# A change to a kernel

A Trainium2 kernel in Tile for eight cores. Each change is traced through the code before it is run; then its result is given, and at the end why.

## The reference

~~~python
import jax, jax.numpy as jnp
from jax import lax
import numpy as np
D_MODEL = 1024
BATCH = 1
SEQ = 2048
DEPTH = 1
HEAD_DIM = 64
MIX_WIDTH = D_MODEL
FOURIER_WIDTH = MIX_WIDTH // 2
ATTN_WIDTH = MIX_WIDTH - FOURIER_WIDTH
N_FOURIER_GROUPS = FOURIER_WIDTH // HEAD_DIM
N_SLOTS = ATTN_WIDTH // HEAD_DIM
DILATED_CONFIGS = ((128, 1), (512, 4), (2048, 16))
N_CFG = len(DILATED_CONFIGS)
N_ATTN_HEADS = N_SLOTS * N_CFG
QKV_WIDTH = N_ATTN_HEADS * HEAD_DIM
IN_WIDTH = 2 * FOURIER_WIDTH + 3 * QKV_WIDTH + ATTN_WIDTH
SPLIT_POINTS = tuple(int(p) for p in np.cumsum([FOURIER_WIDTH, FOURIER_WIDTH, QKV_WIDTH, QKV_WIDTH, QKV_WIDTH]))
NORM_EPS = 1e-6
MASK_VALUE = -1e30
kernel_name = "hymba_fnet_longnet_encoder_block"
def alibi_slopes(n):
    return 2.0 ** (-8.0 * jnp.arange(1, n + 1, dtype=jnp.float32) / n)
def rms_norm(t, w):
    t32 = t.astype(jnp.float32)
    return t32 * lax.rsqrt(jnp.mean(t32 * t32, axis=-1, keepdims=True) + NORM_EPS) * w.astype(jnp.float32)
def dilated_window_attention(q, k, v, window, dilation, slopes):
    B, S, H, DH = q.shape
    radius = window // (2 * dilation)
    blk = radius
    L = S // dilation
    N = B * dilation
    nb = -(-L // blk)
    Lp = nb * blk
    def to_sub(t):
        return t.reshape(B, L, dilation, H, DH).transpose(0, 2, 1, 3, 4).reshape(N, L, H, DH)
    qs, ks, vs = to_sub(q), to_sub(k), to_sub(v)
    qb = jnp.pad(qs, ((0, 0), (0, Lp - L), (0, 0), (0, 0))).reshape(N, nb, blk, H, DH)
    pad_kv = ((0, 0), (blk, Lp - L + blk), (0, 0), (0, 0))
    kp = jnp.pad(ks, pad_kv).reshape(N, nb + 2, blk, H, DH)
    vp = jnp.pad(vs, pad_kv).reshape(N, nb + 2, blk, H, DH)
    kb = jnp.concatenate([kp[:, :-2], kp[:, 1:-1], kp[:, 2:]], axis=2)
    vb = jnp.concatenate([vp[:, :-2], vp[:, 1:-1], vp[:, 2:]], axis=2)
    scores = jnp.einsum('nbqhd,nbkhd->nbhqk', qb, kb)
    a = jnp.arange(blk)[:, None]
    c = jnp.arange(3 * blk)[None, :]
    rel = c - blk - a
    key_pos = jnp.arange(nb)[:, None, None] * blk - blk + c[None]
    valid = (jnp.abs(rel)[None] <= radius) & (key_pos >= 0) & (key_pos < L)
    dist = (jnp.abs(rel) * dilation).astype(jnp.float32)
    bias = -slopes[:, None, None] * dist[None]
    scores = jnp.where(valid[None, :, None], scores + bias[None, None], MASK_VALUE)
    m = jnp.max(scores, axis=-1, keepdims=True)
    p = jnp.exp(scores - m)
    s = jnp.sum(p, axis=-1, keepdims=True)
    o = jnp.einsum('nbhqk,nbkhd->nbqhd', p / s, vb)
    lse = (m + jnp.log(s))[..., 0].transpose(0, 1, 3, 2)
    o = o.reshape(N, Lp, H, DH)[:, :L].reshape(B, dilation, L, H, DH).transpose(0, 2, 1, 3, 4).reshape(B, S, H, DH)
    lse = lse.reshape(N, Lp, H)[:, :L].reshape(B, dilation, L, H).transpose(0, 2, 1, 3).reshape(B, S, H)
    return o, lse
def setup_float32(seed: int = 0) -> dict:
    key = jax.random.key(0)
    ks = jax.random.split(key, 7)
    x = jax.random.normal(ks[0], (BATCH, SEQ, D_MODEL), jnp.float32)
    norm_w = 1.0 + 0.02 * jax.random.normal(ks[1], (D_MODEL,), jnp.float32)
    w_in = jax.random.normal(ks[2], (D_MODEL, IN_WIDTH), jnp.float32) * D_MODEL ** -0.5
    q_norm_w = 1.0 + 0.02 * jax.random.normal(ks[3], (N_ATTN_HEADS, HEAD_DIM), jnp.float32)
    k_norm_w = 1.0 + 0.02 * jax.random.normal(ks[4], (N_ATTN_HEADS, HEAD_DIM), jnp.float32)
    w_fourier = jax.random.normal(ks[5], (N_FOURIER_GROUPS, HEAD_DIM, HEAD_DIM), jnp.float32) * HEAD_DIM ** -0.5
    w_out = jax.random.normal(ks[6], (MIX_WIDTH, D_MODEL), jnp.float32) * MIX_WIDTH ** -0.5
    return {"x": x, "norm_w": norm_w, "w_in": w_in, "q_norm_w": q_norm_w,
            "k_norm_w": k_norm_w, "w_fourier": w_fourier, "w_out": w_out}
def reference_float32(x, norm_w, w_in, q_norm_w, k_norm_w, w_fourier, w_out):
    B, S, _ = x.shape
    slopes = alibi_slopes(N_SLOTS)
    h = x.astype(jnp.float32)
    for _layer in range(DEPTH):
        hn = rms_norm(h, norm_w)
        proj = hn @ w_in.astype(jnp.float32)
        u_f, g_f, q, k, v, g_a = jnp.split(proj, SPLIT_POINTS, axis=-1)
        u_f = u_f.reshape(B, S, N_FOURIER_GROUPS, HEAD_DIM)
        f = jnp.fft.fft2(u_f, axes=(1, 3), norm="ortho").real.astype(jnp.float32)
        f = jnp.einsum('bsgc,gcd->bsgd', f, w_fourier.astype(jnp.float32)).reshape(B, S, FOURIER_WIDTH)
        y_f = f * jax.nn.silu(g_f)
        q = rms_norm(q.reshape(B, S, N_ATTN_HEADS, HEAD_DIM), q_norm_w) * HEAD_DIM ** -0.5
        k = rms_norm(k.reshape(B, S, N_ATTN_HEADS, HEAD_DIM), k_norm_w)
        v = v.reshape(B, S, N_ATTN_HEADS, HEAD_DIM)
        outs, lses = [], []
        for c, (window, dilation) in enumerate(DILATED_CONFIGS):
            sl = slice(c * N_SLOTS, (c + 1) * N_SLOTS)
            o_c, lse_c = dilated_window_attention(q[:, :, sl], k[:, :, sl], v[:, :, sl], window, dilation, slopes)
            outs.append(o_c)
            lses.append(lse_c)
        alpha = jax.nn.softmax(jnp.stack(lses, axis=0), axis=0)
        o = jnp.sum(alpha[..., None] * jnp.stack(outs, axis=0), axis=0).reshape(B, S, ATTN_WIDTH)
        y_a = o * jax.nn.silu(g_a)
        mixed = jnp.concatenate([y_f, y_a], axis=-1) @ w_out.astype(jnp.float32)
        h = h + mixed
    return h.astype(x.dtype)
_drawn_inputs = setup_float32
def setup_float32(seed=0):
    import zlib
    import numpy as np
    out = dict(_drawn_inputs(seed))
    spreads = {}
    factors = {'norm_w': 5.991, 'q_norm_w': 8.0, 'k_norm_w': 8.0}
    for name, (base, spread) in spreads.items():
        noise = np.random.default_rng([zlib.crc32(name.encode()), seed]).standard_normal(out[name].shape)
        drawn = base * np.exp(spread * noise) if base else spread * noise
        out[name] = __import__('jax').numpy.asarray(drawn.astype(out[name].dtype))
    for name, factor in factors.items():
        out[name] = (out[name] * factor).astype(out[name].dtype)
    return out
def setup_inputs():
    return {k: jnp.asarray(v).astype(jnp.bfloat16) for k, v in setup_float32(0).items()}
def reference(**inputs):
    out = reference_float32(**{k: v.astype(jnp.float32) for k, v in inputs.items()})
    return jax.tree.map(lambda v: v.astype(jnp.bfloat16), out)
~~~

## The kernel

This version passes the check below.

~~~python
import math
import ml_dtypes
import numpy as np
import concourse.bass as bass
from concourse import mybir
from concourse.libnrt import PhysicalAddress
from concourse.replica_groups import get_dma_mask_from_physical, logical_to_physical_core_id
BF = mybir.dt.bfloat16
FH = mybir.dt.float16
F32 = mybir.dt.float32
ACT = mybir.ActivationFunctionType
OP = mybir.AluOpType
GROUPS = [list(range(8))]
NEG = -1e30
def input_shard_spec():
    return {}
def _tables():
    p = np.arange(128)
    t = {}
    q = np.arange(128)[:, None]
    k = np.arange(256)[None, :] - 64
    rel = np.abs(k - q)
    bias = np.zeros((8, 128, 1664), np.float32)
    for s in range(8):
        for c, dil in enumerate((1, 4)):
            for v in range(3):
                b = np.where(rel <= 64, -(2.0 ** -(s + 1)) * dil * rel, NEG)
                if v == 1:
                    b[:, :64] = NEG
                if v == 2:
                    b[:, 192:] = NEG
                bias[s, :, c * 768 + v * 256:c * 768 + (v + 1) * 256] = b
        r3 = np.abs(q - np.arange(128)[None])
        bias[s, :, 1536:1664] = np.where(r3 <= 64, -(2.0 ** -(s + 1)) * 16 * r3, NEG)
    t["bias"] = bias
    cols = []
    at = {}
    def add(name, a):
        at[name] = (sum(c.shape[1] for c in cols), a.shape[1])
        cols.append(a.astype(np.float32))
    eye = np.eye(128)
    add("eye", eye)
    add("pair", ((p % 64)[:, None] == (p % 64)[None]) / 1024.0)
    add("ones", np.kron(np.eye(2), np.ones((64, 64))) / 64.0)
    add("f1m", (p // 16)[:, None] == np.arange(8)[None])
    add("f1r", (p % 16)[:, None] == np.arange(16)[None])
    add("f2m", (p // 4)[:, None] == np.arange(32)[None])
    add("f2r", (p % 4)[:, None] == np.arange(4)[None])
    add("b1m", (p % 8)[:, None] == np.arange(8)[None])
    add("b1r", (p // 8)[:, None] == np.arange(16)[None])
    add("b2m", (p % 32)[:, None] == np.arange(32)[None])
    add("b2r", (p // 32)[:, None] == np.arange(4)[None])
    kl, r = p // 16, p % 16
    k2, klc = p // 8, p % 8
    same = kl[:, None] == klc[None]
    ang = 2 * np.pi * r[:, None] * k2[None] / 16
    add("bc", np.cos(ang) * same)
    add("bs", np.sin(ang) * same)
    c64 = np.arange(64)
    a64 = 2 * np.pi * np.outer(c64, c64) / 64
    dd = np.zeros((128, 128))
    dd[:64, :64] = np.cos(a64)
    dd[:64, 64:] = -np.sin(a64)
    add("dd", dd)
    t["const"] = np.concatenate(cols, 1)
    t["at"] = at
    i = np.arange(128)
    ft = np.zeros((128, 16, 2, 128))
    for r_ in range(16):
        a = 2 * np.pi * ((16 * i + r_)[:, None] * i[None]) / 2048
        ft[:, r_, 0] = np.cos(a)
        ft[:, r_, 1] = np.sin(a)
    t["ft"] = ft
    return t
def kernel(tc, ins, outs):
    nc = tc.nc
    x = ins["x"][0]
    out = outs[0][0]
    w_in, w_out = ins["w_in"], ins["w_out"]
    T = _tables()
    bf = ml_dtypes.bfloat16
    d_bias = nc.inline_tensor(T["bias"].astype(bf), name="c_bias")
    d_const = nc.inline_tensor(T["const"].astype(bf), name="c_const")
    d_ft = nc.inline_tensor(T["ft"].astype(bf), name="c_ft")
    at = T["at"]
    ncst = T["const"].shape[1]
    d_turn = nc.dram_tensor("d_turn", [128, 16, 128], BF)
    d_v = nc.dram_tensor("d_v", [2560, 256], BF)
    with tc.sbuf_pool(name="sb", bufs=1) as sb, tc.sbuf_pool(name="wk", bufs=2) as wk, \
            tc.psum_pool(name="ps", bufs=3) as ps, tc.psum_pool(name="ps1", bufs=1) as ps1, \
            tc.psum_pool(name="ps2", bufs=2) as ps2:
        nc.scalar.add_instruction(mybir.InstLoadActFuncSet(
            name=nc.get_next_instruction_name(), engine=mybir.EngineType.Activation, act_func_set_id=6))
        pid = nc.sync.partition_id()
        def mm(*a, **k):
            tc.keep_in_program_order(nc.tensor.matmul(*a, **k))
        def tp(*a):
            tc.keep_in_program_order(nc.tensor.transpose(*a))
        xo = sb.tile([128, 4, 512], BF, name="xo")
        xv = x.rearrange("(j c i) (h f) -> c j h i f", j=4, c=8, h=2)
        def load_x(j):
            nc.sync.dma_start(out=xo[:, j, :], in_=xv[bass.ds(pid, 1), j].rearrange("a h i f -> (a h) i f"))
        cst = sb.tile([128, ncst], BF, name="cst")
        nc.scalar.dma_start(out=cst[:], in_=d_const[:, :])
        nwr = sb.tile([8, 128], BF, name="nwr")
        nc.scalar.dma_start(out=nwr[:], in_=ins["norm_w"].rearrange("(k p) -> k p", p=128))
        def C(name):
            a, n = at[name]
            return cst[:, a:a + n]
        eye = C("eye")
        def load_w(tile, slot, g):
            nc.sync.dma_start(
                out=tile[:, :, slot * 64:(slot + 1) * 64],
                in_=w_in.rearrange("(k p) f -> p k f", p=128)[:, :, bass.ds(pid * 64 + g * 512, 64)],
            )
        wt = {n: sb.tile([128, 8, 128], BF, name="w" + n) for n in "ABCG"}
        wv = sb.tile([128, 8, 256], BF, name="wv")
        bias = sb.tile([128, 1664], BF, name="bias")
        load_x(0)
        for i, g in enumerate((2, 3, 5, 6, 4, 7)):
            load_w(wt["ABC"[i // 2]], i % 2, g)
            if i in (1, 2, 3):
                load_x(i)
        hwr = sb.tile([1, 6, 64], BF, name="hwr")
        for i, n in enumerate(("q_norm_w", "k_norm_w")):
            nc.sync.dma_start(out=hwr[0:1, 3 * i:3 * i + 3, :], in_=ins[n].rearrange("(c s) d -> s c d", c=3)[bass.ds(pid, 1)])
        def load_rest(after):
            for t in (wv[0:1, 0, 0:256:64], bias[0:1, 0:1], wt["G"][0:1, 0, 0:128:64], ft[0:1, 0, 0, 0:1], wfg[0:1, 0:1], zero[0:1, 0, 0:1]):
                nc.vector.tensor_copy(out=t, in_=after.to_broadcast([1, t.shape[1]]))
            for a in (0, 2304):
                nc.sync.dma_start(out=d_v[a:a + 256, :].rearrange("(a p) c -> p a c", p=128), in_=zero[:])
            nc.sync.dma_start(out=bias[:], in_=d_bias[bass.ds(pid, 1), :, :].rearrange("a p f -> (a p) f"))
            for i, g in enumerate((8, 9, 10, 0)):
                load_w(wv, i, g)
            load_w(wt["G"], 0, 1)
            load_w(wt["G"], 1, 11)
            nc.sync.dma_start(out=ft[:], in_=d_ft[:, :, :, :])
            nc.sync.dma_start(out=wfg[:], in_=ins["w_fourier"][bass.ds(pid, 1), :, :].rearrange("a p f -> (a p) f"))
        wfg = sb.tile([64, 64], BF, name="wfg")
        zero = sb.tile([128, 2, 256], BF, name="zero")
        nc.gpsimd.memset(zero[:], 0.0)
        ft = sb.tile([128, 16, 2, 128], BF, name="ft", tag="t8")
        eps = sb.tile([128, 1], F32, name="eps")
        nc.vector.memset(eps[:], 1e-6)
        one = sb.tile([1, 1], BF, name="one")
        nc.vector.memset(one[:], 1.0)
        pw = ps1.tile([128, 8], F32, name="pw", tag="misc")
        mm(pw[:], lhsT=nwr[:], rhs=eye[0:8, 0:8], start=True, stop=True)
        nw = sb.tile([128, 8], F32, name="nw")
        nc.vector.tensor_copy(out=nw[:], in_=pw[:])
        hn = sb.tile([128, 4, 8, 512], FH, name="hn", tag="t32")
        pair = sb.tile([128, 128], F32, name="pair")
        nc.vector.tensor_copy(out=pair[:], in_=C("pair"))
        eyeh = sb.tile([128, 128], FH, name="eyeh")
        nc.vector.tensor_copy(out=eyeh[:], in_=eye)
        ss = sb.tile([128, 4], F32, name="ss")
        rs = sb.tile([128, 4], F32, name="rs")
        lnx = sb.tile([128, 4], F32, name="lnx")
        mine = sb.tile([128, 4, 8, 64], FH, name="mine", tag="t4a")
        with tc.collective(replica_groups=GROUPS, shared_outs=[hn[:]], sems=4) as cc:
            def pin(ins):
                tc.keep_in_program_order(ins)
            def square(j):
                sq = wk.tile([128, 512], F32, name="xsq", tag="wa")
                pin(nc.vector.tensor_tensor_reduce(
                    out=sq[:], in0=xo[:, j, :], in1=xo[:, j, :], scale=1.0, scalar=0.0, op0=OP.mult, op1=OP.add,
                    accum_out=ss[:, j:j + 1]))
            def normalise(j):
                pm = ps1.tile([128, 1], F32, name="pm", tag="misc")
                mm(pm[:], lhsT=pair[:], rhs=ss[:, j:j + 1], start=True, stop=True)
                nc.scalar.activation(out=lnx[:, j:j + 1], in_=pm[:], func=ACT.Ln, bias=eps[:, 0:1])
                nc.scalar.activation(out=rs[:, j:j + 1], in_=lnx[:, j:j + 1], func=ACT.Exp, scale=-0.5)
                xs = wk.tile([128, 512], FH, name="xs")
                pin(nc.vector.tensor_scalar(out=xs[:], in0=xo[:, j, :], scalar1=rs[:, j:j + 1], scalar2=None, op0=OP.mult))
                pt = ps.tile([128, 4, 128], FH, name="pt", tag="mm")
                for k in range(4):
                    tp(pt[:, k, :], xs[:, k * 128:(k + 1) * 128], eyeh[:])
                return pt
            def send(j, pt):
                pin(nc.vector.tensor_tensor(
                    out=mine[:, j].rearrange("p (h k) t -> p k h t", h=2), in0=pt[:].rearrange("p k (h t) -> p k h t", h=2),
                    in1=nw[:].rearrange("p (h k) -> p k h", h=2).unsqueeze(3).to_broadcast([128, 4, 2, 64]), op=OP.mult))
                inc = cc.remote_dma_broadcast_einops(
                    hn[:, j], mine[:, j].rearrange("p k t -> p (k t)"), remote_sem=cc.sems[j], repeat="R p f -> S p R f")
                cc.wait_inc(cc.sems[j], inc, acquire=[hn[:, j]])
            square(0)
            for j in range(4):
                pt = normalise(j)
                if j < 3:
                    square(j + 1)
                send(j, pt)
        load_rest(mine[0:1, 3, 0, 0:1])
        hw = sb.tile([128, 3], F32, name="hw")
        def head_weights():
            ph = ps1.tile([128, 3], F32, name="ph", tag="misc")
            for a in range(3):
                for h in range(2):
                    i = (0, 1, 3, 4, 2, 5)[2 * a + h]
                    mm(ph[h * 64:(h + 1) * 64, a:a + 1], lhsT=hwr[0:1, i, :], rhs=one[:], start=True, stop=True)
            nc.vector.tensor_copy(out=hw[:], in_=ph[:])
            nc.vector.tensor_scalar(out=hw[:, 0:1], in0=ph[:, 0:1], scalar1=0.125, scalar2=None, op0=OP.mult)
            nc.vector.tensor_scalar(out=hw[0:64, 2:3], in0=ph[0:64, 2:3], scalar1=0.125, scalar2=None, op0=OP.mult)
        def hview(j):
            return hn[:, j].rearrange("p c (k t) -> p c k t", k=8)
        nat = sb.tile([128, 8, 2048], FH, name="nat", tag="big")
        natv = nat[:].rearrange("p k (j c t) -> p j k c t", j=4, c=8)
        for j in range(4):
            nc.vector.tensor_copy(out=natv[:, j], in_=hview(j).rearrange("p c k t -> p k c t"))
        qk = sb.tile([128, 2048 + 2 * 2560 + 4096], FH, name="qk", tag="qk")
        q12 = qk[:, 0:2048]
        k1 = qk[:, 2048:4608]
        k2 = qk[:, 4608:7168]
        q3 = qk[:, 7168:9216]
        k3 = qk[:, 9216:11264]
        tc.keep_in_program_order(nc.gpsimd.memset(k1[64:128, :], 0.0))
        tc.keep_in_program_order(nc.gpsimd.memset(k2[0:64, :], 0.0))
        tc.keep_in_program_order(nc.gpsimd.memset(k3[64:128, :], 0.0))
        for k, lo in ((k1, 0), (k2, 64)):
            tc.keep_in_program_order(nc.gpsimd.memset(k[lo:lo + 64, 0:256], 0.0))
            tc.keep_in_program_order(nc.gpsimd.memset(k[lo:lo + 64, 2304:2560], 0.0))
        P1 = sb.tile([128, 16, 256], BF, name="P1")
        P2 = sb.tile([128, 16, 256], BF, name="P2")
        P3 = sb.tile([128, 16, 128], BF, name="P3")
        nm = sb.tile([128, 48], F32, name="nm")
        mb = sb.tile([128, 48], BF, name="mb")
        def soft(P, col, nk, bias_at, pS, idx):
            S = wk.tile([128, 256], F32, name="S", tag="S", bufs=4)
            nc.vector.tensor_tensor_reduce(
                out=S[:, 0:nk], in0=pS[:, 0:nk], in1=bias[:, bias_at:bias_at + nk], scale=-1.0, scalar=3e38,
                op0=OP.add, op1=OP.min, accum_out=nm[:, col:col + 1])
            nc.scalar.activation(out=P[:, idx, :], in_=S[:, 0:nk], func=ACT.Exp, scale=-1.0, bias=nm[:, col:col + 1])
        def att1(b):
            pS = ps2.tile([128, 256], F32, name="pS", tag="S")
            mm(pS[:], lhsT=q12[:, b * 128:(b + 1) * 128], rhs=k1[:, 192 + b * 128:448 + b * 128], start=True, stop=True)
            soft(P1, b, 256, {0: 256, 15: 512}.get(b, 0), pS, b)
        def att2(j, r4):
            pS = ps2.tile([128, 256], F32, name="pS", tag="S")
            q0 = j * 512 + r4
            mm(pS[:], lhsT=q12[:, q0:q0 + 509:4], rhs=k2[:, q0:q0 + 1021:4], start=True, stop=True)
            soft(P2, 16 + j * 4 + r4, 256, 768 + {0: 256, 3: 512}.get(j, 0), pS, j * 4 + r4)
        def att3(r):
            pS = ps2.tile([128, 256], F32, name="pS", tag="S")
            mm(pS[:, 0:128], lhsT=q3[:, r::16], rhs=k3[:, r::16], start=True, stop=True)
            soft(P3, 32 + r, 128, 1536, pS, r)
        def proj(wn, j, mid=None):
            pp = ps.tile([128, 512], F32, name="pp", tag="mm")
            for k in range(8):
                if k == 6 and mid:
                    mid()
                mm(pp[:], lhsT=wt[wn][:, k, :], rhs=hview(j)[:, :, k, :], start=(k == 0), stop=(k == 7))
            return pp
        ones_b = C("ones")
        def finish(j, a, pp, sq):
            pn = ps1.tile([128, 512], F32, name="pn", tag="misc")
            mm(pn[:], lhsT=ones_b, rhs=sq[:], start=True, stop=True)
            ln = wk.tile([128, 512], F32, name="ln", tag="wb")
            nc.scalar.activation(out=ln[:], in_=pn[:], func=ACT.Ln, bias=eps[:, 0:1])
            rr = wk.tile([128, 512], F32, name="rr", tag="wc")
            nc.scalar.activation(out=rr[:], in_=ln[:], func=ACT.Exp, scale=-0.5)
            t0 = j * 512
            parts = [
                [(q12[:, t0:t0 + 512], 0, 128)],
                [(k1[0:64, 256 + t0:768 + t0], 0, 64), (k2[64:128, 256 + t0:768 + t0], 64, 128)],
                [(q3[:, t0:t0 + 512], 0, 128), (k3[0:64, t0:t0 + 512], 64, 128)],
            ][a]
            for dst, lo, hi in parts:
                nc.vector.scalar_tensor_tensor(
                    out=dst, in0=pp[lo:hi, :], scalar=hw[lo:hi, a:a + 1], in1=rr[lo:hi, :], op0=OP.mult, op1=OP.mult)
        todo = []
        def score():
            if todo:
                f, *args = todo.pop(0)
                f(*args)
        prev = []
        def last():
            while prev:
                finish(*prev.pop(0))
        V1 = sb.tile([128, 17, 128], BF, name="V1")
        V2 = sb.tile([128, 20, 128], BF, name="V2")
        V3 = sb.tile([128, 16, 128], BF, name="V3")
        U = sb.tile([128, 16, 64], BF, name="U")
        for v in (V1, V2, V3):
            tc.keep_in_program_order(nc.gpsimd.memset(v[:, :, 0:64], 1.0))
        VS = sb.tile([128, 16, 256], BF, name="VS", tag="vs")
        pv = None
        def value(i, slots):
            nonlocal pv
            if i % 2 == 0:
                pv = ps2.tile([128, 2, 256], F32, name="pv", tag="O")
            for k in range(8):
                if k == 3:
                    last()
                if k in slots:
                    score()
                mm(pv[:, i % 2, :], lhsT=nat[:, k, i * 128:i * 128 + 128], rhs=wv[:, k, :], start=(k == 0), stop=(k == 7))
            if i % 2:
                nc.vector.tensor_copy(out=VS[:, i - 1:i + 1, :], in_=pv[:])
            if i % 4 == 3:
                t0 = 256 + (i // 4) * 512
                nc.sync.dma_start(out=d_v[t0:t0 + 512, :].rearrange("(b p) c -> p b c", p=128), in_=VS[:, i - 3:i + 1, :])
        for j in range(4):
            for a, wn in enumerate("ABC"):
                pp = proj(wn, j, last if j == 0 else score)
                sq = wk.tile([128, 512], BF, name="sq")
                nc.scalar.activation(out=sq[:], in_=pp[:], func=ACT.Square)
                prev.append((j, a, pp, sq))
                if j == 0 and a == 0:
                    head_weights()
                if j:
                    value(4 * (j - 1) + a, (6,))
            if j:
                value(4 * j - 1, (3, 6))
            todo += [(att1, b) for b in range(4 * j - 1, 4 * j + 3) if b >= 0]
            if j:
                todo += [(att2, j - 1, r4) for r4 in range(4)]
        todo += [(att1, 15)] + [(att2, 3, r4) for r4 in range(4)] + [(att3, r) for r in range(16)]
        for i in range(12, 16):
            value(i, (2, 4, 6))
        d_mid = d_v[256:2304, :].rearrange("(p r) c -> p r c", r=16)
        nc.sync.dma_start(out=U[:], in_=d_mid[:, :, 192:256])
        nc.sync.dma_start(out=V1[:, :, 64:128], in_=d_v[192:2368, 0:64].rearrange("(b p) c -> p b c", p=128))
        for j in range(5):
            nc.sync.dma_start(out=V2[:, j * 4:j * 4 + 4, 64:128], in_=d_v[j * 512:j * 512 + 512, 64:128].rearrange("(p r) c -> p r c", r=4))
        nc.sync.dma_start(out=V3[:, :, 64:128], in_=d_mid[:, :, 128:192])
        wo = sb.tile([128, 8, 1024], BF, name="wo", tag="qk")
        wov = w_out.rearrange("(s g d) f -> s d g f", s=2, d=64)
        for s in range(2):
            tc.keep_in_program_order(nc.sync.dma_start(out=wo[s * 64:(s + 1) * 64, :, :], in_=wov[s]))
        sg = sb.tile([128, 4, 512], BF, name="sg")
        gh = sb.tile([128, 4, 512], BF, name="gh")
        def gate(j, slots=()):
            pp = ps.tile([128, 512], F32, name="pp", tag="mm")
            for k in range(8):
                if k in slots:
                    score()
                mm(pp[:], lhsT=wt["G"][:, k, :], rhs=hview(j)[:, :, k, :], start=(k == 0), stop=(k == 7))
            nc.vector.tensor_copy(out=gh[:, j, :], in_=pp[:])
        def silu(j):
            e1 = wk.tile([128, 512], F32, name="e1", tag="wa")
            nc.scalar.activation(out=e1[:], in_=gh[:, j, :], func=ACT.Exp, scale=-1.0)
            e2 = wk.tile([128, 512], F32, name="e2", tag="wb")
            nc.scalar.activation(out=e2[:], in_=e1[:], func=ACT.Ln, bias=1.0)
            e3 = wk.tile([128, 512], F32, name="e3", tag="wc")
            nc.scalar.activation(out=e3[:], in_=e2[:], func=ACT.Exp, scale=-1.0)
            nc.gpsimd.tensor_tensor(out=sg[:, j, :], in0=gh[:, j, :], in1=e3[:], op=OP.mult)
        gate(0, (0, 1, 3, 4, 6, 7))
        gate(1, (0, 1, 3, 4, 6, 7))
        nc.vector.tensor_scalar(out=mb[:, 0:32], in0=nm[:, 0:32], scalar1=-1.0, scalar2=None, op0=OP.mult)
        l1 = sb.tile([128, 16, 8], BF, name="l1")
        nc.vector.tensor_tensor(
            out=l1[:], in0=mb[:, 0:16].unsqueeze(2).to_broadcast([128, 16, 8]),
            in1=C("f1m").unsqueeze(1).to_broadcast([128, 16, 8]), op=OP.mult)
        l2 = sb.tile([128, 4, 4, 32], BF, name="l2")
        for r4 in range(4):
            nc.vector.tensor_tensor(
                out=l2[:, r4], in0=mb[:, 16 + r4:32:4].unsqueeze(2).to_broadcast([128, 4, 32]),
                in1=C("f2m").unsqueeze(1).to_broadcast([128, 4, 32]), op=OP.mult)
        pl = ps1.tile([128, 2, 16], F32, name="pl", tag="misc")
        mm(pl[:, 0, :], lhsT=l1[:].rearrange("p b i -> p (b i)"), rhs=C("f1r"), start=True, stop=False, skip_group_check=True)
        for r4 in range(4):
            mm(pl[:, 1, r4::4], lhsT=l2[:, r4].rearrange("p j i -> p (j i)"), rhs=C("f2r"), start=False, stop=(r4 == 3), skip_group_check=True)
        while todo:
            score()
        nc.vector.tensor_scalar(out=mb[:, 32:48], in0=nm[:, 32:48], scalar1=-1.0, scalar2=None, op0=OP.mult)
        mt = sb.tile([128, 16], F32, name="mt")
        nc.vector.tensor_tensor(out=mt[:], in0=pl[:, 0, :], in1=mb[:, 32:48], op=OP.max)
        M = sb.tile([128, 16], BF, name="M")
        nc.vector.tensor_tensor(out=M[:], in0=pl[:, 1, :], in1=mt[:], op=OP.max)
        b1 = sb.tile([128, 8, 16], BF, name="b1")
        nc.vector.tensor_tensor(
            out=b1[:], in0=M[:].unsqueeze(1).to_broadcast([128, 8, 16]),
            in1=C("b1m").unsqueeze(2).to_broadcast([128, 8, 16]), op=OP.mult)
        b2 = sb.tile([128, 4, 32, 4], BF, name="b2")
        for r4 in range(4):
            nc.vector.tensor_tensor(
                out=b2[:, r4], in0=M[:, r4::4].unsqueeze(1).to_broadcast([128, 32, 4]),
                in1=C("b2m").unsqueeze(2).to_broadcast([128, 32, 4]), op=OP.mult)
        G = sb.tile([128, 16, 128], BF, name="G", tag="t4b")
        def fourier1(g):
            pg = ps.tile([128, 4, 2, 64], F32, name="pg", tag="mm")
            for b in range(4):
                r = g * 4 + b
                for z in range(2):
                    mm(pg[:, b, z, :], lhsT=ft[:, r, z, :], rhs=U[:, r, :], start=True, stop=True)
            e = nc.scalar.copy if g % 2 else nc.vector.tensor_copy
            e(out=G[:, g * 4:(g + 1) * 4, :], in_=pg[:].rearrange("p b z c -> p b (z c)"))
            if g % 2:
                nc.sync.dma_start(out=d_turn[:, g * 4 - 4:g * 4 + 4, :], in_=G[:, g * 4 - 4:g * 4 + 4, :])
        pwm = ps1.tile([128, 64], F32, name="pwm", tag="misc")
        mm(pwm[:], lhsT=C("dd")[0:64, :], rhs=wfg[:], start=True, stop=True)
        wm = sb.tile([128, 64], BF, name="wm")
        nc.vector.tensor_scalar(out=wm[:], in0=pwm[:], scalar1=1.0 / math.sqrt(2048 * 64), scalar2=None, op0=OP.mult)
        for g in range(4):
            fourier1(g)
        GT = sb.tile([128, 16, 192], BF, name="GT", tag="t6")
        d_kl = d_turn.rearrange("(kh kl) r c -> (kl r) kh c", kl=8)
        for h in range(2):
            nc.sync.dma_start(out=GT[:, h * 8:h * 8 + 8, 64:192], in_=d_kl[:, h * 8:h * 8 + 8, :])
        gate(2)
        pb = ps1.tile([128, 2, 16], F32, name="pb", tag="misc")
        mm(pb[:, 0, :], lhsT=b1[:].rearrange("p i r -> p (i r)"), rhs=C("b1r"), start=True, stop=False, skip_group_check=True)
        for r4 in range(4):
            mm(pb[:, 1, r4::4], lhsT=b2[:, r4].rearrange("p i q -> p (i q)"), rhs=C("b2r"), start=False, stop=(r4 == 3), skip_group_check=True)
        dm = sb.tile([128, 48], F32, name="dm")
        nc.vector.scalar_tensor_tensor(
            out=dm[:, 0:32], in0=nm[:, 0:32], scalar=-1.0, in1=pb[:].rearrange("p a b -> p (a b)"), op0=OP.mult, op1=OP.subtract)
        nc.vector.scalar_tensor_tensor(
            out=dm[:, 32:48], in0=nm[:, 32:48], scalar=-1.0, in1=M[:], op0=OP.mult, op1=OP.subtract)
        wc = sb.tile([128, 48], F32, name="wc")
        nc.scalar.activation(out=wc[:], in_=dm[:], func=ACT.Exp)
        gate(3)
        def scale(P, i, col, eng):
            w = wc[:, col:col + 1]
            if eng == "A":
                nc.scalar.activation(out=P[:, i, :], in_=P[:, i, :], func=ACT.Copy, scale=w)
            else:
                e = nc.vector if eng == "D" else nc.gpsimd
                e.tensor_scalar(out=P[:, i, :], in0=P[:, i, :], scalar1=w, scalar2=None, op0=OP.mult)
        for i in range(16):
            scale(P3, i, 32 + i, "D")
        for i in range(16):
            scale(P1, i, i, "D")
            scale(P2, i, 16 + i, "AAGAGAAG"[i % 8])
        PT = sb.tile([128, 80, 128], BF, name="PT", tag="big")
        P1T = PT[:, 0:32].rearrange("p (b h) q -> p b h q", h=2)
        P2T = PT[:, 32:64].rearrange("p (b h) q -> p b h q", h=2)
        P3T = PT[:, 64:80]
        n = nb = 0
        def evac(dst, src):
            nonlocal n
            n += 1
            if n % 2:
                nc.vector.tensor_copy(out=dst, in_=src)
            else:
                nc.scalar.copy(out=dst, in_=src)
        def bank(shape):
            nonlocal nb
            nb += 1
            return ps2.tile(shape, BF, name="pT", tag="SO"[nb % 2])
        def trans3(g):
            pt = bank([128, 8, 128])
            for b in range(8):
                tp(pt[:, b, :], P3[:, g * 8 + b, :], eye)
            evac(P3T[:, g * 8:(g + 1) * 8, :], pt[:])
        def trans(g):
            for P, PTx in ((P1, P1T), (P2, P2T)):
                pt = bank([128, 4, 2, 128])
                for b in range(4):
                    for h in range(2):
                        tp(pt[:, b, h, :], P[:, g * 4 + b, h * 128:(h + 1) * 128], eye)
                evac(PTx[:, g * 4:(g + 1) * 4], pt[:])
        for j in range(4):
            silu(j)
        trans3(0)
        trans3(1)
        nc.vector.tensor_scalar(out=GT[:, :, 0:64], in0=GT[:, :, 128:192], scalar1=-1.0, scalar2=None, op0=OP.mult)
        for g in range(4):
            trans(g)
        PQ = sb.tile([128, 2048], BF, name="PQ", tag="t4b")
        for be in range(4):
            pq = ps.tile([128, 512], F32, name="pq", tag="mm")
            pqv = pq[:].rearrange("p (k2 h kl) -> p k2 h kl", k2=16, h=4)
            for h in range(4):
                kh = 4 * be + h
                for z, (lo, tab) in enumerate(((64, "bc"), (0, "bs"))):
                    mm(pqv[:, :, h, :], lhsT=GT[:, kh, lo:lo + 128], rhs=C(tab).rearrange("p (k2 kl) -> p k2 kl", k2=16),
                                     start=(h == 0 and z == 0), stop=(h == 3 and z == 1), skip_group_check=True)
            nc.vector.tensor_copy(out=PQ[:].rearrange("p (k2 g f) -> p g k2 f", k2=16, g=4)[:, be], in_=pq[:].rearrange("p (k2 f) -> p k2 f", k2=16))
        y = sb.tile([128, 4, 512], BF, name="y", tag="vs")
        for j in range(4):
            pf = ps.tile([64, 512], F32, name="pf", tag="mm")
            mm(pf[:], lhsT=wm[:], rhs=PQ[:, j * 512:(j + 1) * 512], start=True, stop=True)
            nc.vector.tensor_tensor(out=y[0:64, j, :], in0=pf[:], in1=sg[0:64, j, :], op=OP.mult)
        yg = sb.tile([128, 4, 8, 64], BF, name="yg", tag="t8")
        fin = sb.tile([128, 4, 512], BF, name="fin", tag="t4a")
        allo = sb.tile([128, 4, 8, 512], BF, name="allo", tag="t32")
        outv = out.rearrange("(j c i) f -> j i c f", j=4, c=8)
        with tc.collective(replica_groups=GROUPS, shared_outs=[yg[:], allo[:]], sems=8) as cc:
            def pv(j):
                po = ps2.tile([128, 512], F32, name="po", tag="O")
                ops = []
                for r in range(16):
                    ops.append((po[:, r::16], V3[:, r, :], P3T[:, r, j * 32:(j + 1) * 32]))
                for b in range(4):
                    for h in range(2):
                        ops.append((po[:, b * 128:(b + 1) * 128], V1[:, 4 * j + b + h, :], P1T[:, 4 * j + b, h, :]))
                for r4 in range(4):
                    for h in range(2):
                        ops.append((po[:, r4::4], V2[:, (j + h) * 4 + r4, :], P2T[:, 4 * j + r4, h, :]))
                for i, (o_, l_, r_) in enumerate(ops):
                    mm(o_, lhsT=l_, rhs=r_, start=(i == 0), stop=(i == len(ops) - 1), skip_group_check=True)
                ld = wk.tile([64, 512], F32, name="ld", tag="wb")
                nc.scalar.activation(out=ld[:], in_=po[0:64, :], func=ACT.Ln)
                rd = wk.tile([128, 512], F32, name="rd", tag="wc")
                nc.scalar.activation(out=rd[64:128, :], in_=ld[:], func=ACT.Exp, scale=-1.0)
                ya = wk.tile([128, 512], F32, name="ya", tag="wa")
                nc.vector.tensor_tensor(out=ya[64:128, :], in0=po[64:128, :], in1=rd[64:128, :], op=OP.mult)
                nc.vector.tensor_tensor(out=y[64:128, j, :], in0=ya[64:128, :], in1=sg[64:128, j, :], op=OP.mult)
                inc = cc.remote_dma_broadcast_einops(
                    yg[:, j], y[:, j, :].rearrange("p (c t) -> p c t", c=8), remote_sem=cc.sems[j], rearrange="R p S f -> S p R f")
                cc.wait_inc(cc.sems[j], inc, acquire=[yg[:, j]])
            def project(j):
                pr = ps.tile([128, 512], F32, name="pr", tag="mm")
                for R in range(8):
                    for h in range(2):
                        mm(pr[h * 64:(h + 1) * 64, :], lhsT=yg[:, j, R, :], rhs=wo[:, R, h * 512:(h + 1) * 512],
                                         start=(R == 0), stop=(R == 7), skip_group_check=True)
                nc.vector.tensor_tensor(out=fin[:, j, :], in0=pr[:], in1=xo[:, j, :], op=OP.add)
                for arm in tc.SwitchCoreId([mybir.EngineType.Pool]):
                    base = arm.logical - arm.logical % 8
                    rank = arm.logical % 8
                    phys = [logical_to_physical_core_id(base + r, arm.node_id_4) for r in range(8)]
                    root = PhysicalAddress.from_phys(phys[0], node_id=arm.node_id_4)
                    if rank:
                        cc.remote_dma(
                            allo[:, j, rank, :], fin[:, j, :], remote_sem=cc.sems[4 + j], pid=root.pnc, routing_id=root.rid,
                            dma_engine_mask=get_dma_mask_from_physical(phys[rank], phys[0]))
                    else:
                        n = sum(get_dma_mask_from_physical(p_, phys[0]).bit_count() for p_ in phys[1:])
                        cc.wait_inc(cc.sems[4 + j], n, acquire=[allo[:, j]])
            for step in (pv, 0), (pv, 1), (pv, 2), (project, 0), (pv, 3), (project, 1), (project, 2), (project, 3):
                step[0](step[1])
        with tc.If(pid == 0):
            for j in range(4):
                for h in range(2):
                    nc.sync.dma_start(out=outv[j, :, 0, h * 512:(h + 1) * 512], in_=fin[h * 64:(h + 1) * 64, j, :])
                    nc.sync.dma_start(out=outv[j, :, 1:8, h * 512:(h + 1) * 512], in_=allo[h * 64:(h + 1) * 64, j, 1:8])
~~~

## The check

Each version is built for the chip and then run in the instruction-level simulator with its race detector on. The run must end, and the outputs must be finite and agree with the reference within bounds. A version can fail by a data race, a semaphore race, a deadlock, NaN or inf, wrong values, a read of memory that it has not written, or a refusal by the build. The simulator fills memory that was never written with NaN and refuses most reads of bytes that still belong to an earlier tile. Tile gives a tile its slot at its first write; tiles of one tag take their slots in the order in which the code first writes them, while other ready work may be reordered; a deadlock over slots is found when the kernel is built.

## Change 1, to the kernel above

~~~diff
--- before.py
+++ after.py
@@ -298,34 +298,29 @@
             if i % 4 == 3:
                 t0 = 256 + (i // 4) * 512
                 nc.sync.dma_start(out=d_v[t0:t0 + 512, :].rearrange("(b p) c -> p b c", p=128), in_=VS[:, i - 3:i + 1, :])
+        def mid():
+            last()
+            score()
         for j in range(4):
             for a, wn in enumerate("ABC"):
-                pp = proj(wn, j, last if j == 0 else score)
+                pp = proj(wn, j, mid)
                 sq = wk.tile([128, 512], BF, name="sq")
                 nc.scalar.activation(out=sq[:], in_=pp[:], func=ACT.Square)
                 prev.append((j, a, pp, sq))
                 if j == 0 and a == 0:
                     head_weights()
-                if j:
-                    value(4 * (j - 1) + a, (6,))
-            if j:
-                value(4 * j - 1, (3, 6))
             todo += [(att1, b) for b in range(4 * j - 1, 4 * j + 3) if b >= 0]
             if j:
                 todo += [(att2, j - 1, r4) for r4 in range(4)]
         todo += [(att1, 15)] + [(att2, 3, r4) for r4 in range(4)] + [(att3, r) for r in range(16)]
-        for i in range(12, 16):
-            value(i, (2, 4, 6))
+        for i in range(16):
+            value(i, (2, 4, 6) if i % 2 else (4, 6))
         d_mid = d_v[256:2304, :].rearrange("(p r) c -> p r c", r=16)
         nc.sync.dma_start(out=U[:], in_=d_mid[:, :, 192:256])
         nc.sync.dma_start(out=V1[:, :, 64:128], in_=d_v[192:2368, 0:64].rearrange("(b p) c -> p b c", p=128))
         for j in range(5):
             nc.sync.dma_start(out=V2[:, j * 4:j * 4 + 4, 64:128], in_=d_v[j * 512:j * 512 + 512, 64:128].rearrange("(p r) c -> p r c", r=4))
         nc.sync.dma_start(out=V3[:, :, 64:128], in_=d_mid[:, :, 128:192])
-        wo = sb.tile([128, 8, 1024], BF, name="wo", tag="qk")
-        wov = w_out.rearrange("(s g d) f -> s d g f", s=2, d=64)
-        for s in range(2):
-            tc.keep_in_program_order(nc.sync.dma_start(out=wo[s * 64:(s + 1) * 64, :, :], in_=wov[s]))
         sg = sb.tile([128, 4, 512], BF, name="sg")
         gh = sb.tile([128, 4, 512], BF, name="gh")
         def gate(j, slots=()):
@@ -343,8 +338,9 @@
             e3 = wk.tile([128, 512], F32, name="e3", tag="wc")
             nc.scalar.activation(out=e3[:], in_=e2[:], func=ACT.Exp, scale=-1.0)
             nc.gpsimd.tensor_tensor(out=sg[:, j, :], in0=gh[:, j, :], in1=e3[:], op=OP.mult)
-        gate(0, (0, 1, 3, 4, 6, 7))
-        gate(1, (0, 1, 3, 4, 6, 7))
+        while todo:
+            score()
+        gate(0)
         nc.vector.tensor_scalar(out=mb[:, 0:32], in0=nm[:, 0:32], scalar1=-1.0, scalar2=None, op0=OP.mult)
         l1 = sb.tile([128, 16, 8], BF, name="l1")
         nc.vector.tensor_tensor(
@@ -359,8 +355,6 @@
         mm(pl[:, 0, :], lhsT=l1[:].rearrange("p b i -> p (b i)"), rhs=C("f1r"), start=True, stop=False, skip_group_check=True)
         for r4 in range(4):
             mm(pl[:, 1, r4::4], lhsT=l2[:, r4].rearrange("p j i -> p (j i)"), rhs=C("f2r"), start=False, stop=(r4 == 3), skip_group_check=True)
-        while todo:
-            score()
         nc.vector.tensor_scalar(out=mb[:, 32:48], in0=nm[:, 32:48], scalar1=-1.0, scalar2=None, op0=OP.mult)
         mt = sb.tile([128, 16], F32, name="mt")
         nc.vector.tensor_tensor(out=mt[:], in0=pl[:, 0, :], in1=mb[:, 32:48], op=OP.max)
@@ -396,6 +390,64 @@
         d_kl = d_turn.rearrange("(kh kl) r c -> (kl r) kh c", kl=8)
         for h in range(2):
             nc.sync.dma_start(out=GT[:, h * 8:h * 8 + 8, 64:192], in_=d_kl[:, h * 8:h * 8 + 8, :])
+        pb = ps1.tile([128, 2, 16], F32, name="pb", tag="misc")
+        mm(pb[:, 0, :], lhsT=b1[:].rearrange("p i r -> p (i r)"), rhs=C("b1r"), start=True, stop=False, skip_group_check=True)
+        for r4 in range(4):
+            mm(pb[:, 1, r4::4], lhsT=b2[:, r4].rearrange("p i q -> p (i q)"), rhs=C("b2r"), start=False, stop=(r4 == 3), skip_group_check=True)
+        dm = sb.tile([128, 48], F32, name="dm")
+        nc.vector.scalar_tensor_tensor(
+            out=dm[:, 0:32], in0=nm[:, 0:32], scalar=-1.0, in1=pb[:].rearrange("p a b -> p (a b)"), op0=OP.mult, op1=OP.subtract)
+        nc.vector.scalar_tensor_tensor(
+            out=dm[:, 32:48], in0=nm[:, 32:48], scalar=-1.0, in1=M[:], op0=OP.mult, op1=OP.subtract)
+        wc = sb.tile([128, 48], F32, name="wc")
+        nc.scalar.activation(out=wc[:], in_=dm[:], func=ACT.Exp)
+        gate(2)
+        gate(3)
+        wo = sb.tile([128, 8, 1024], BF, name="wo", tag="qk")
+        wov = w_out.rearrange("(s g d) f -> s d g f", s=2, d=64)
+        for s in range(2):
+            tc.keep_in_program_order(nc.sync.dma_start(out=wo[s * 64:(s + 1) * 64, :, :], in_=wov[s]))
+        def scale(P, i, col, eng):
+            w = wc[:, col:col + 1]
+            if eng == "A":
+                nc.scalar.activation(out=P[:, i, :], in_=P[:, i, :], func=ACT.Copy, scale=w)
+            else:
+                e = nc.vector if eng == "D" else nc.gpsimd
+                e.tensor_scalar(out=P[:, i, :], in0=P[:, i, :], scalar1=w, scalar2=None, op0=OP.mult)
+        for i in range(16):
+            scale(P3, i, 32 + i, "DA"[i % 2])
+        for i in range(16):
+            scale(P1, i, i, "D")
+            scale(P2, i, 16 + i, "GAGD"[i % 4])
+        PT = sb.tile([128, 80, 128], BF, name="PT", tag="big")
+        P1T = PT[:, 0:32].rearrange("p (b h) q -> p b h q", h=2)
+        P2T = PT[:, 32:64].rearrange("p (b h) q -> p b h q", h=2)
+        P3T = PT[:, 64:80]
+        n = nb = 0
+        def evac(dst, src):
+            nonlocal n
+            n += 1
+            if n % 2:
+                nc.vector.tensor_copy(out=dst, in_=src)
+            else:
+                nc.scalar.copy(out=dst, in_=src)
+        def bank(shape):
+            nonlocal nb
+            nb += 1
+            return ps2.tile(shape, BF, name="pT", tag="SO"[nb % 2])
+        def trans3(g):
+            pt = bank([128, 8, 128])
+            for b in range(8):
+                tp(pt[:, b, :], P3[:, g * 8 + b, :], eye)
+            evac(P3T[:, g * 8:(g + 1) * 8, :], pt[:])
+        def trans(g):
+            for P, PTx in ((P1, P1T), (P2, P2T)):
+                pt = bank([128, 4, 2, 128])
+                for b in range(4):
+                    for h in range(2):
+                        tp(pt[:, b, h, :], P[:, g * 4 + b, h * 128:(h + 1) * 128], eye)
+                evac(PTx[:, g * 4:(g + 1) * 4], pt[:])
+        gate(1)
         gate(2)
         pb = ps1.tile([128, 2, 16], F32, name="pb", tag="misc")
         mm(pb[:, 0, :], lhsT=b1[:].rearrange("p i r -> p (i r)"), rhs=C("b1r"), start=True, stop=False, skip_group_check=True)
~~~

### Trace

1. The hunks, in order.
 - Projection loop: a new `mid()` runs `last()` and `score()` in every `proj`. The interleaved `value` calls go, and all 16 run afterwards with slots `(4, 6)` or `(2, 4, 6)`. Touched: PSUM tags "mm", "misc", "S", "O"; tiles q12, k1, k2, q3, k3, VS; DRAM `d_v`.
 - `wo` (tag "qk") and its two DMAs leave their early place.
 - `gate(0, ...)` and `gate(1, ...)` become a `while todo` drain and `gate(0)`.
 - The later drain, after the `pl` products, goes.
 - After the GT loads a block is added: pb, dm, wc, `gate(2)`, `gate(3)`, wo, `scale` with its loops, PT, the helpers and `gate(1)`. The context after it goes on with the old `gate(2)` and `pb = ...`. No hunk removes anything below that point.

2. Projection loop: can a score read q or k columns that `finish` has not written? At j=0 todo is empty, so `score()` does nothing. After j=0, todo holds att1(0..2). At j=1, a=0, k=6, `last()` finishes (0, C) and then att1(0) runs. It reads q12[0:128] and k1[192:448]: memset columns plus tokens 0..191, finished earlier. att1(2) reads k1[448:704], tokens to 447, all from j=0.
 Middle trip: after j=1, att1(3..6) and att2(0, r) are queued. att1(6) reads k1[960:1216], tokens to 959. att2(0, 3) ends at column 1023, token 767. Both lie below 1024, whose A and B parts finished inside j=1.
 Last trip: att2(3, r) and att3 need j=3. The entry (3, C) stays in `prev` until `value(0)`, whose `if k == 3: last()` precedes slots 4 and 6. This is why even values have no slot 2. For i=1 slot 2 comes after that finish. It closes.

3. Does every score run? 48 entries are queued: 16 att1, 16 att2, 16 att3. Projections take 9 (three each at j=1, 2, 3). The values offer 8·2 + 8·3 = 40 places for the remaining 39. So `while todo` before `gate(0)` finds nothing, and nm[:, 0:48] has all its writers ahead of `mb` and `pl`. Removing the later drain loses nothing.

4. Can the pinned TensorE order lock over slots? One unfinished `pp` and the current one take two of the three "mm" slots. `finish` needs `sq`, written by an activation of the previous, complete projection, not of the projection in progress. `ph` in `head_weights` takes "misc" before the first `pn` and is freed by its `hw` copies. `pS` has two slots freed by `soft`; `pv` has two freed by the VS copy. Banks total 3 + 1 + 4 = 8 as before. No cycle appears.

5. Values: `pv` for i and i+1 fills two column halves of one bank, each group with `start=(k == 0)`. The Trainium skill's PSUM page says a group-starting matmul clears the bits of the whole bank in the written quadrants. The second half opens only after the first group's k=7, and `score` matmuls go to another tag, so no open partial sum is hit. VS stores still fire at i = 3, 7, 11, 15, before the U, V1, V2, V3 loads in program order. It closes.

6. wo: it takes the one slot of tag "qk". All scores, the readers of `qk`, are issued earlier, and Tile's release waits for them. Its first reader is `project`. It closes.

7. What does the code read after the added block? Added: `pb`, `dm`, `wc`, `gate(2)`, `gate(3)`, `wo`, scale loops, PT, helpers, `gate(1)`. Then the old lines follow: `gate(2)`, `pb`, its products, `dm`, `wc = sb.tile(...)`, `gate(3)`, `def scale`, both scale loops, `PT = ...`, helpers. Is the repetition harmless?
 - Gates: `gh[:, 2, :]` and `gh[:, 3, :]` are written twice with the same values; `hn` is still live, since `allo` writes tag "t32" later. `silu` follows all of them. Harmless.
 - pb, dm, wc: the second tiles of tags "dm" and "wc" wait in their single slots for the readers of the first; nothing later reads the first ones, as the old `scale` looks at `wc` only after its rebinding. nm, M, b1, b2 are unchanged, so the second wc equals the first. No deadlock.
 - PT: the first tile is never written, so takes no slot; the second takes "big" from `nat`, whose readers are done. Whether the builder objects to an unused tile is not shown.
 - Scale loops: these are in place: `e.tensor_scalar(out=P[:, i, :], in0=P[:, i, :], scalar1=w, ...)`. This one is not idempotent.

8. Operands of the first loops: "DA"[i % 2] and "GAGD"[i % 4] select ScalarE, VectorE or GpSimd on SBUF bf16 tiles with a [128, 1] fp32 scalar from SBUF. No PSUM goes to GpSimd. The second loop on the same P slices is ordered by tracked dependencies, so there is no race.

9. Following the double scaling: `soft` leaves P = exp(s − m). One scaling by wc = exp(m − M) gives exp(s − M), the common base that makes the three windows addable. Two scalings give exp(s − m)·exp(2(m − M)), so the windows are mixed with weights proportional to exp(2m)·sum instead of exp(m)·sum. The ones columns of V1, V2, V3 build the denominator from the same P, so normalisation removes a factor common to all windows, but not one that differs between them.

10. Can it turn non-finite? mb is a bf16 rounding of m; for m in 128..256 the spacing is 1, so the excess of m over M is about 0.5 and wc² stays near e at most. The winning window keeps a sum near 1, so `Ln` is finite. No NaN.

11. Is the error visible? With the factor 8 on both head weights, q entries are about 1 after the 0.125 and k entries about 8, so scores spread about 64. Window maxima often differ by tens, where wc is 1 or 0 and squaring changes nothing. For gaps of a few units it matters: at gap 1 with equal sums, weights 0.73/0.27 become 0.88/0.12, a shift of 0.15 times the difference of two value vectors. Perhaps a tenth of token-head pairs lie in that range. `norm_w` near 6 makes values and gates large, so `mixed` far exceeds the residual `x` and does not hide it. A rough estimate is 3 to 4 percent in the attention part, scattered in clear outliers. The bounds are not printed, but this is a systematic error well beyond bf16 rounding.

12. Forecast: schedule, slots and PSUM groups hold. The certain fault on every schedule is the surviving second scale pass, which squares the window weights and leaves finite outputs that are wrong where windows compete. The remaining doubt is whether the unseen bounds are loose enough to let it by.

Verdict before the run: it gives wrong values (chance of passing: 10 in 100).

### Result

The version gave wrong values.

~~~text
AssertionError: relative error 3.795304e-02 > 2e-2
assert 0.03795304312757598 < 0.02
~~~

## Trying a fix

Steps 7 and 9 found it: the relative error 3.795304e-02, over the bound 2e-2, fits the second pass over P1, P2 and P3. A repair must leave one pass; dropping the old loops keeps the change's earlier position and its "DA" and "GAGD" split.

~~~diff
--- before.py
+++ after.py
@@ -469,9 +469,4 @@
                 e = nc.vector if eng == "D" else nc.gpsimd
                 e.tensor_scalar(out=P[:, i, :], in0=P[:, i, :], scalar1=w, scalar2=None, op0=OP.mult)
-        for i in range(16):
-            scale(P3, i, 32 + i, "D")
-        for i in range(16):
-            scale(P1, i, i, "D")
-            scale(P2, i, 16 + i, "AAGAGAAG"[i % 8])
         PT = sb.tile([128, 80, 128], BF, name="PT", tag="big")
         P1T = PT[:, 0:32].rearrange("p (b h) q -> p b h q", h=2)
~~~

Each P slice is then multiplied by its wc column once, before its transpose, so all three windows share the base M. The repeated gates and the second pb, dm and wc remain but write the same values; the second wc goes unread, as xsq does already. No new slot demand arises. The small doubt is a second error hidden under the 3.8e-2, or a schedule that shifts without the second pass. Chance of passing: 93 in 100.

The patched version passed the check.

The run confirms that one scaling pass is enough; the patched version was not run on a chip. The patch cures the fault and keeps the change's order. It gives up only the old loops' engine split. The repeated `gate(2)`, `gate(3)`, `pb`, `dm` and `wc` stay as redundant work. Deleting the new loops and keeping the old ones would mend the arithmetic too, but would take back the earlier position; that was not run.

## Why change 1 failed

The rule comes from the code: a multiplication with `out` equal to `in0` and a factor other than 0 or 1 is not idempotent, so a tracked order between two copies makes the result definite, not right. Before the change, one pass stood between `soft` and the transposes. A chip would give wrong values too, since two multiplications by the same column square the factor there as well.

The trace in hindsight. Step 7 singled out the loops as "not idempotent" and step 9 decided the case. The counts hold on recount: 48 scores, 9 + 39 places used, 8 banks, weights 0.73/0.27 against 0.88/0.12.

Step 2 gives a wrong reason in "This is why even values have no slot 2". Nine scores have run before `value(0)`, so the next in `todo` is att2(0, 2), which reads nothing that (3, C) writes, and the later even values come after that finish. The step's finding that no score reads unwritten columns stands.

Step 10 is too narrow: "wc² stays near e at most" holds only for m up to 256. For m in 256..512 bf16 spacing is 2, the excess reaches 1 and wc² reaches e²; scores of that size are possible with the step 11 spread of 64. This stays finite, so its conclusion stands.

Step 11 rested on a guess ("Perhaps a tenth of token-head pairs") and on unprinted bounds. The result settles the bound at 2e-2, and its number falls inside the guessed 3 to 4 percent, though that guess was for the attention part alone. It also settles step 7's doubt: the build accepted the unwritten first PT. The passing run bears out step 7's "Harmless" for the gates, which the patched version still repeats.

To carry over. When a change moves a block earlier, check that the old copy is gone; if both remain, sort the repeated statements into those that rewrite the same value and those that update a buffer in place, such as a scaling with `out` equal to `in0`.
